# A change to a kernel

A Trainium2 kernel in Tile. Each change is traced through the code before it is run; then its result is given, and at the end why.

## The inputs

From the reference program:

~~~python
D_MODEL = 1024
BATCH = 1
SEQ = 2048
DEPTH = 1
CHUNK = 64
POOL_WIDTH = D_MODEL // 2
POOL_GROUPS = 4
POOL_GROUP_DIM = POOL_WIDTH // POOL_GROUPS
POOL_WINDOWS = (2, 4, 8, 16)
CONV_WIDTH = D_MODEL // 2
CONV_K = 31
D_FF = 4 * D_MODEL
IN_COLS = POOL_WIDTH + 2 * CONV_WIDTH + 2 * D_MODEL
EPS = 1e-6
kernel_name = "hybrid_pool_conformer_conv_gated_block"
_drawn_inputs = setup_inputs
def setup_inputs(seed: int = 0) -> dict:
    key = jax.random.key(seed)
    ks = jax.random.split(key, 20)
    L, D = DEPTH, D_MODEL
    nrm = lambda k, shape, fan_in: jax.random.normal(k, shape, jnp.float32) * (fan_in ** -0.5)
    gain = lambda k, shape: 1.0 + 0.05 * jax.random.normal(k, shape, jnp.float32)
    return {
        "x": jax.random.normal(ks[0], (BATCH, SEQ, D), jnp.float32),
        "norm_mix_pre": gain(ks[1], (L, D)),
        "w_in": nrm(ks[2], (L, D, IN_COLS), D),
        "pool_w": nrm(ks[3], (L, POOL_GROUPS, POOL_GROUP_DIM, POOL_GROUP_DIM), POOL_GROUP_DIM),
        "pool_scale": gain(ks[4], (L, POOL_WIDTH)),
        "w_pool_out": nrm(ks[5], (L, POOL_WIDTH, D), POOL_WIDTH),
        "conv_w": nrm(ks[6], (L, CONV_K, CONV_WIDTH), CONV_K),
        "conv_b": 0.02 * jax.random.normal(ks[7], (L, CONV_WIDTH), jnp.float32),
        "conv_ln_g": gain(ks[8], (L, CONV_WIDTH)),
        "conv_ln_b": 0.02 * jax.random.normal(ks[9], (L, CONV_WIDTH), jnp.float32),
        "w_conv_out": nrm(ks[10], (L, CONV_WIDTH, D), CONV_WIDTH),
        "w_o": nrm(ks[11], (L, D, D), D),
        "norm_mix_post": gain(ks[12], (L, D)),
        "norm_mlp_pre": gain(ks[13], (L, D)),
        "w_up": nrm(ks[14], (L, D, D_FF), D),
        "w_down": nrm(ks[15], (L, D_FF, D), D_FF),
        "norm_mlp_post": gain(ks[16], (L, D)),
    }
def setup_inputs(seed=0):
    import zlib
    import numpy as np
    out = dict(_drawn_inputs(seed))
    spreads = {}
    factors = {'conv_b': 3.583, 'conv_ln_b': 6.818}
    for name, (base, spread) in spreads.items():
        noise = np.random.default_rng([zlib.crc32(name.encode()), seed]).standard_normal(out[name].shape)
        drawn = base * np.exp(spread * noise) if base else spread * noise
        out[name] = __import__('jax').numpy.asarray(drawn.astype(out[name].dtype))
    for name, factor in factors.items():
        out[name] = (out[name] * factor).astype(out[name].dtype)
    return out
~~~

## The kernel

This version passes the check below.

~~~python
from contextlib import ExitStack
import concourse.bass as bass
import concourse.tile as tile
from concourse import mybir
from concourse._compat import with_exitstack
from concourse.masks import make_identity
F32 = mybir.dt.float32
F32R = mybir.dt.float32r
I32 = mybir.dt.int32
AF = mybir.ActivationFunctionType
ALU = mybir.AluOpType
NOSYNC = mybir.DependencyInfo(mybir.DependencyClass.NoSync, mybir.DependencyReason.SCHED_ONLY)
P = 128
D = 1024
SEQ = 2048
T = 512
NB = SEQ // T
DC = D // P
CW = 512
CC = CW // P
TAPS = 31
DFF = 4096
WINDOWS = (2, 4, 8, 16)
HALO = 16
EPS = 1e-6
AHEAD = 150
URGENT = 1000
MAGIC = float(0x5F3759DF)
C_PRE = 0
C_PSC = 8
C_CB = 12
C_LG = 16
C_LB = 20
C_POST = 24
C_MPRE = 32
C_MPOST = 40
C_CNT = 48
C_CW = C_CNT + 4 * HALO
NCONST = C_CW + CC * TAPS
def f32(ap):
    return ap.bitcast(F32)
@with_exitstack
def block_kernel(
    ctx: ExitStack,
    tc: tile.TileContext,
    xt: bass.AP,
    w_in: bass.AP,
    w_pool: bass.AP,
    w_po: bass.AP,
    w_co: bass.AP,
    w_o: bass.AP,
    w_up: bass.AP,
    w_down: bass.AP,
    params: bass.AP,
    out: bass.AP,
):
    nc = tc.nc
    def pool(name, bufs, **kw):
        return ctx.enter_context(tc.tile_pool(name=name, bufs=bufs, **kw))
    PS = dict(space=bass.MemoryType.PSUM)
    p_const = pool("const", 1)
    p_a = pool("pa", 16)
    p_b = pool("pb", 16)
    p_x = pool("px", 16)
    p_acc = pool("pacc", 8)
    p_yz = pool("pyz", 9)
    p_tr = pool("ptr", 5)
    p_sg = pool("psg", 3)
    p_u = pool("pu", 2)
    p_s = pool("psc", 2)
    p_ss = pool("pss", 2)
    p_r = pool("prr", 2)
    p_sm = pool("psm", 4)
    p_wr = pool("pwr", 2)
    p_wh = pool("pwh", 3)
    p_wl = pool("pwl", 3)
    ps_mm = pool("psmm", 5, **PS)
    ps_st = pool("psst", 1, **PS)
    ps_rb = pool("psrb", 2, **PS)
    seq = [0]
    def nm(s):
        seq[0] += 1
        return f"{s}_{seq[0]}"
    def mk(pl, tag, dt=F32, shape=(P, T)):
        return pl.tile(list(shape), dt, tag=tag, name=nm(tag))
    cst = p_const.tile([P, NCONST], F32, tag="cst", name="cst")
    nc.sync.dma_start(cst, params)
    ident = p_const.tile([P, P], F32, tag="ident", name="ident")
    make_identity(nc, ident)
    ones = p_const.tile([P, P], F32, tag="ones", name="ones")
    nc.gpsimd.memset(ones, 1.0)
    inv_d = p_const.tile([P, 1], F32, tag="invd", name="inv_d")
    nc.gpsimd.memset(inv_d, 1.0 / D)
    inv_c = p_const.tile([P, 1], F32, tag="invc", name="inv_c")
    nc.gpsimd.memset(inv_c, 1.0 / CW)
    mean_c = p_const.tile([P, P], F32, tag="meanc", name="mean_c")
    nc.gpsimd.memset(mean_c, 1.0 / CW)
    v = [p_const.tile([P, TAPS - 1 + T], F32, tag=f"v{c}", name=f"v{c}") for c in range(CC)]
    uh = [p_const.tile([P, HALO], F32, tag=f"uh{c}", name=f"uh{c}") for c in range(CC)]
    for c in range(CC):
        nc.gpsimd.memset(v[c][:, : TAPS - 1], 0.0)
        nc.gpsimd.memset(uh[c], 0.0)
    def col(i):
        return cst[:, i : i + 1]
    def load_w(src, n=D):
        with tc.high_priority(offset=AHEAD):
            raw = mk(p_wr, "wr", F32, (P, D))
            hi = mk(p_wh, "wh", F32R, (P, D))
            lo = mk(p_wl, "wl", F32R, (P, D))
            nc.sync.dma_start(raw[:, :n], src)
            nc.scalar.copy(hi[:, :n], raw[:, :n])
            nc.vector.tensor_tensor(lo[:, :n], raw[:, :n], f32(hi[:, :n]), op=ALU.subtract)
        return hi, lo
    def product(w, at, rhs, lab="mm", c0=0, c1=T):
        ps = ps_mm.tile([P, T], F32, tag="mm", name=nm(lab))
        n = len(rhs)
        order = [(0, k, p) for k in range(n - 1) for p in (0, 1)]
        order += [(1, k, 0) for k in range(n - 1)]
        order += [(0, n - 1, 0), (0, n - 1, 1), (1, n - 1, 0)]
        for i, (wp, k, xp) in enumerate(order):
            nc.tensor.matmul(
                ps[:, c0:c1],
                w[wp][:, (at + k) * P : (at + k + 1) * P],
                rhs[k][xp][:, c0:c1],
                start=(i == 0),
                stop=(i == len(order) - 1),
            )
        return ps[:, c0:c1]
    def split(src, pl, tag):
        hi = mk(pl, tag, F32R)
        lo = mk(pl, tag, F32R)
        nc.scalar.copy(hi, src)
        i = nc.vector.tensor_tensor(lo, src, f32(hi), op=ALU.subtract)
        return (hi, lo), i
    def add_square(ss, src, first):
        if first:
            nc.scalar.activation(ss, src, AF.Square)
        else:
            sq = mk(p_tr, "tr")
            nc.scalar.activation(sq, src, AF.Square)
            nc.vector.tensor_tensor(ss, ss, sq, op=ALU.add)
    def inv_rms(ss, inv_n):
        with tc.high_priority(offset=URGENT):
            return inv_rms_(ss, inv_n)
    def inv_rms_(ss, inv_n):
        G = T // P
        st = mk(ps_st, "st", F32, (P, G))
        for g in range(G):
            nc.tensor.matmul(
                st[:, g : g + 1], ss[:, g * P : (g + 1) * P], inv_n, start=True, stop=True
            )
        a = mk(p_sm, "sa", F32, (P, G))
        nc.vector.tensor_scalar(a, st, EPS, None, op0=ALU.add)
        h = mk(p_sm, "sh", I32, (P, G))
        nc.vector.tensor_scalar(h, a.bitcast(I32), 1, None, op0=ALU.logical_shift_right)
        y = mk(p_sm, "sy", I32, (P, G))
        nc.vector.tensor_scalar(y, h, -1.0, MAGIC, op0=ALU.mult, op1=ALU.add)
        y = f32(y)
        for _ in range(3):
            t = mk(p_sm, "s1", F32, (P, G))
            nc.vector.tensor_tensor(t, y, y, op=ALU.mult)
            t2 = mk(p_sm, "s2", F32, (P, G))
            nc.vector.scalar_tensor_tensor(t2, t, -0.5, a, op0=ALU.mult, op1=ALU.mult)
            y2 = mk(p_sm, "sy", F32, (P, G))
            nc.vector.scalar_tensor_tensor(y2, t2, 1.5, y, op0=ALU.add, op1=ALU.mult)
            y = y2
        dg = mk(p_tr, "tr")
        nc.vector.tensor_tensor(
            dg.rearrange("p (g q) -> p g q", g=G),
            ident.unsqueeze(1).to_broadcast([P, G, P]),
            y.unsqueeze(2).to_broadcast([P, G, P]),
            op=ALU.mult,
        )
        rb = mk(ps_rb, "rb")
        nc.tensor.matmul(rb, ones, dg, start=True, stop=True)
        return rb
    def load_x(b):
        x = []
        for c in range(DC):
            t = mk(p_x, "x")
            nc.sync.dma_start(t, xt[b, :, c * T : (c + 1) * T])
            x.append(t)
        return x
    def norm_in(x):
        ss = mk(p_ss, "ss")
        for c in range(DC):
            add_square(ss, x[c], c == 0)
        rb = inv_rms(ss, inv_d)
        r = mk(p_r, "r")
        nc.scalar.copy(r, rb)
        return r
    def normed(x, r, gain, pl, tag, after=None):
        h = []
        for c in range(DC):
            t = mk(p_tr, "tr")
            i = nc.vector.scalar_tensor_tensor(t, x[c], col(gain + c), r, op0=ALU.mult, op1=ALU.mult)
            if after is not None:
                tc.add_manual_dep(i.ins, after, NOSYNC, reason="slots")
            hc, _ = split(t, pl, tag)
            h.append(hc)
        return h
    def glu(h, first):
        for c in range(CC):
            if not first:
                nc.vector.tensor_copy(v[c][:, : TAPS - 1], v[c][:, T:])
            w = load_w(w_in[12 - CC + c])
            pg = product(w, 0, h, 'glug')
            sg = mk(p_sg, "sg")
            nc.scalar.activation(sg, pg, AF.Sigmoid)
            w = load_w(w_in[4 + c])
            pa = product(w, 0, h, 'glua')
            nc.vector.tensor_tensor(v[c][:, TAPS - 1 :], pa, sg, op=ALU.mult)
    def conv_steps(z):
        y = []
        for c in range(CC):
            acc = mk(p_yz, "yz")
            y.append(acc)
            for k in range(TAPS):
                wk = col(C_CW + c * TAPS + k)
                if k == 0:
                    nc.vector.tensor_scalar(
                        acc, v[c][:, :T], wk, col(C_CB + c), op0=ALU.mult, op1=ALU.add
                    )
                else:
                    nc.vector.scalar_tensor_tensor(
                        acc, v[c][:, k : k + T], wk, acc, op0=ALU.mult, op1=ALU.add
                    )
                yield
        sm = mk(p_ss, "ss")
        nc.vector.tensor_tensor(sm, y[0], y[1], op=ALU.add)
        for c in range(2, CC):
            nc.vector.tensor_tensor(sm, sm, y[c], op=ALU.add)
        mu = mk(ps_rb, "rb")
        nc.tensor.matmul(mu, mean_c, sm, start=True, stop=True)
        yield
        ss = mk(p_ss, "ss")
        for c in range(CC):
            nc.vector.tensor_tensor(y[c], y[c], mu, op=ALU.subtract)
            add_square(ss, y[c], c == 0)
            yield
        rb = inv_rms(ss, inv_c)
        yield
        for c in range(CC):
            nc.vector.tensor_tensor(y[c], y[c], rb, op=ALU.mult)
            sg = mk(p_tr, "tr")
            nc.scalar.activation(sg, y[c], AF.Sigmoid, scale=col(C_LG + c), bias=col(C_LB + c))
            ln = mk(p_tr, "tr")
            nc.scalar.activation(ln, y[c], AF.Identity, scale=col(C_LG + c), bias=col(C_LB + c))
            nc.vector.tensor_tensor(y[c], ln, sg, op=ALU.mult)
            zc, _ = split(y[c], p_yz, "yz")
            z.append(zc)
            yield
    def pooled(g, ps, first):
        w = WINDOWS[g]
        u = mk(p_u, "u", F32, (P, HALO + T))
        nc.vector.tensor_copy(u[:, :HALO], uh[g])
        nc.scalar.copy(u[:, HALO:], ps)
        nc.vector.tensor_copy(uh[g], u[:, T:])
        s, m = u, 1
        while m < w:
            lo = HALO - (w - 2 * m)
            s2 = mk(p_s, "s", F32, (P, HALO + T))
            nc.vector.tensor_tensor(
                s2[:, lo:], s[:, lo:], s[:, lo - m : HALO + T - m], op=ALU.add
            )
            s, m = s2, 2 * m
        if first:
            nc.vector.tensor_tensor(
                s[:, HALO : HALO + w],
                s[:, HALO : HALO + w],
                cst[:, C_CNT + g * HALO : C_CNT + g * HALO + w],
                op=ALU.mult,
            )
        t = mk(p_tr, "tr")
        nc.vector.scalar_tensor_tensor(
            t, s[:, HALO:], 1.0 / w, u[:, HALO:], op0=ALU.mult, op1=ALU.subtract
        )
        return t
    def mixer(b, h, z, pl, tag, bg):
        pw = load_w(w_pool, CW)
        pin = []
        for g in range(CC):
            ps = product(load_w(w_in[g]), 0, h, 'pool')
            t = pooled(g, ps, b == 0)
            pin.append(split(t, pl, tag)[0])
            bg(7)
        mixed = []
        ma = []
        def mix(g):
            ps = product(pw, g, [pin[g]], 'mix')
            hi, lo = mk(pl, tag, F32R), mk(pl, tag, F32R)
            nc.scalar.activation(hi, ps, AF.Copy, scale=col(C_PSC + g))
            nc.vector.scalar_tensor_tensor(
                lo, ps, col(C_PSC + g), f32(hi), op0=ALU.mult, op1=ALU.subtract
            )
            mixed.append((hi, lo))
        wpo = wco = None
        sgs = {}
        LAG = 2
        for m in range(DC + LAG):
            if m < DC:
                pg = product(load_w(w_in[12 + m]), 0, h, "ga")
                sg = mk(p_sg, "sg")
                nc.scalar.activation(sg, pg, AF.Sigmoid)
                sgs[m] = sg
            if m == LAG - 1:
                for g in range(CC):
                    mix(g)
            m -= LAG
            if m < 0:
                continue
            if m % 2 == 0:
                wpo = load_w(w_po[m // 2])
            pa = product(wpo, CC * (m % 2), mixed, "A")
            t = mk(p_acc, "acc")
            nc.vector.tensor_tensor(t, pa, sgs.pop(m), op=ALU.mult)
            ma.append(t)
            bg(14)
        bg(1000)
        merged = []
        last = None
        for m in range(DC):
            pg = product(load_w(w_in[20 + m]), 0, h, 'gb')
            sg = mk(p_tr, "tr")
            nc.scalar.activation(sg, pg, AF.Sigmoid)
            if m % 2 == 0:
                wco = load_w(w_co[m // 2])
            pb = product(wco, CC * (m % 2), z, 'B')
            nc.vector.tensor_tensor(sg, pb, sg, op=ALU.mult)
            nc.vector.tensor_tensor(sg, sg, ma[m], op=ALU.add)
            hl, last = split(sg, pl, tag)
            merged.append(hl)
        return merged, last.ins.name
    def out_proj(merged):
        o = []
        ss = mk(p_ss, "ss")
        for m in range(DC):
            ps = product(load_w(w_o[m]), 0, merged, 'wo')
            t = mk(p_acc, "acc")
            nc.scalar.copy(t, ps)
            add_square(ss, ps, m == 0)
            o.append(t)
        return o, ss
    def residual(x, o, ss, gain):
        rb = inv_rms(ss, inv_d)
        for m in range(DC):
            nc.vector.scalar_tensor_tensor(o[m], o[m], col(gain + m), rb, op0=ALU.mult, op1=ALU.mult)
            nc.vector.tensor_tensor(x[m], x[m], o[m], op=ALU.add)
            yield m
    def mlp(h2, pl, tag, bg, at_end):
        acc = []
        ss = None
        name = None
        for q in range(4):
            f = []
            for j in range(8):
                ps = product(load_w(w_up[8 * q + j]), 0, h2, 'up')
                t = mk(p_tr, "tr")
                nc.scalar.activation(t, ps, AF.Relu)
                nc.scalar.activation(t, t, AF.Square)
                hl, last = split(t, pl, tag)
                name = last.ins.name
                f.append(hl)
                bg(3)
            if q == 3:
                at_end(name)
                ss = mk(p_ss, "ss")
            for m in range(DC):
                ps = product(load_w(w_down[8 * q + m]), 0, f, 'down')
                if q == 0:
                    t = mk(p_acc, "acc")
                    acc.append(t)
                    nc.scalar.copy(t, ps)
                else:
                    nc.vector.tensor_tensor(acc[m], acc[m], ps, op=ALU.add)
                if q == 3:
                    add_square(ss, acc[m], m == 0)
                bg(3)
        return acc, ss
    A, B = (p_a, "a"), (p_b, "b")
    x = load_x(0)
    r = norm_in(x)
    h = normed(x, r, C_PRE, *A)
    glu(h, True)
    z = []
    conv = conv_steps(z)
    def bg(n):
        for _ in range(n):
            if next(conv, 0) == 0:
                break
    for b in range(NB):
        z_now = z
        merged, name = mixer(b, h, z_now, *B, bg)
        if b + 1 < NB:
            xn = load_x(b + 1)
            rn = norm_in(xn)
            hg = normed(xn, rn, C_PRE, *A, after=name)
        o, ss = out_proj(merged)
        if b + 1 < NB:
            glu(hg, False)
            z = []
            conv = conv_steps(z)
        ss2 = mk(p_ss, "ss")
        for m in residual(x, o, ss, C_POST):
            add_square(ss2, x[m], m == 0)
        h2 = normed(x, inv_rms(ss2, inv_d), C_MPRE, *B)
        nxt = []
        def at_end(name):
            if b + 1 < NB:
                nxt.extend(normed(xn, rn, C_PRE, *B, after=name))
        acc, ss = mlp(h2, *A, bg, at_end)
        bg(1000)
        for m in residual(x, acc, ss, C_MPOST):
            nc.sync.dma_start(out[b, :, m * T : (m + 1) * T], x[m])
        if b + 1 < NB:
            x, h = xn, nxt
        A, B = B, A
def kernel(**inputs):
    import numpy as np
    import concourse.bacc as bacc
    from concourse.bass_utils import run_bass_kernel_spmd
    g = {k: np.asarray(a)[0] for k, a in inputs.items()}
    def tiles(w):
        k, m = w.shape
        return w.reshape(k // P, P, m // P, P).transpose(2, 1, 0, 3)
    def pairs(w):
        return tiles(w).reshape(4, 2, P, 4, P).transpose(0, 2, 1, 3, 4)
    def cols(w):
        return w.reshape(-1, P).T
    counts = np.stack(
        [w / np.minimum(np.arange(1, HALO + 1, dtype=np.float32), w) for w in WINDOWS]
    ).astype(np.float32)
    params = np.concatenate(
        [
            cols(g["norm_mix_pre"]),
            cols(g["pool_scale"]),
            cols(g["conv_b"]),
            cols(g["conv_ln_g"]),
            cols(g["conv_ln_b"]),
            cols(g["norm_mix_post"]),
            cols(g["norm_mlp_pre"]),
            cols(g["norm_mlp_post"]),
            np.broadcast_to(counts.reshape(1, -1), (P, 4 * HALO)),
            g["conv_w"].reshape(TAPS, CC, P).transpose(2, 1, 0).reshape(P, CC * TAPS),
        ],
        axis=1,
    )
    arrays = {
        "xt": g["x"].reshape(NB, T, DC, P).transpose(0, 3, 2, 1).reshape(NB, P, DC * T),
        "w_in": tiles(g["w_in"]).reshape(28, P, D),
        "w_pool": g["pool_w"].transpose(1, 0, 2).reshape(P, CW),
        "w_po": pairs(g["w_pool_out"]).reshape(4, P, D),
        "w_co": pairs(g["w_conv_out"]).reshape(4, P, D),
        "w_o": tiles(g["w_o"]).reshape(8, P, D),
        "w_up": tiles(g["w_up"]).reshape(32, P, D),
        "w_down": np.stack([tiles(w) for w in g["w_down"].reshape(4, D, D)]).reshape(32, P, D),
        "params": params,
    }
    arrays = {k: np.ascontiguousarray(a) for k, a in arrays.items()}
    nc = bacc.Bacc("TRN2", target_bir_lowering=False, num_devices=1)
    args = [nc.dram_tensor(k, a.shape, F32, kind="ExternalInput").ap() for k, a in arrays.items()]
    args.append(nc.dram_tensor("out", (NB, P, DC * T), F32, kind="ExternalOutput").ap())
    with tile.TileContext(nc) as tc:
        block_kernel(tc, *args)
    r = run_bass_kernel_spmd(nc, [arrays], core_ids=[0])
    y = np.asarray(r.results[0]["out"]).reshape(NB, P, DC, T)
    return y.transpose(0, 3, 2, 1).reshape(1, SEQ, D)
~~~

## The check

Each version is built for the chip and then run in the instruction-level simulator with its race detector on. The run must end, and the outputs must be finite and agree with the reference within bounds. A version can fail by a data race, a semaphore race, a deadlock, NaN or inf, wrong values, a read of memory that it has not written, or a refusal by the build. The simulator fills memory that was never written with NaN and refuses most reads of bytes that still belong to an earlier tile. Tile gives a tile its slot at its first write; tiles of one tag take their slots in the order in which the code first writes them, while other ready work may be reordered; a deadlock over slots is found when the kernel is built.

## Change 1, to the kernel above

~~~diff
--- before.py
+++ after.py
@@ -87,14 +87,14 @@
     nc.sync.dma_start(cst, params)
     ident = p_const.tile([P, P], F32, tag="ident", name="ident")
     make_identity(nc, ident)
-    ones = p_const.tile([P, P], F32, tag="ones", name="ones")
-    nc.gpsimd.memset(ones, 1.0)
+    ones = p_const.tile([P, P], F32R, tag="ones", name="ones")
+    nc.gpsimd.memset(f32(ones), 1.0)
     inv_d = p_const.tile([P, 1], F32, tag="invd", name="inv_d")
     nc.gpsimd.memset(inv_d, 1.0 / D)
     inv_c = p_const.tile([P, 1], F32, tag="invc", name="inv_c")
     nc.gpsimd.memset(inv_c, 1.0 / CW)
-    mean_c = p_const.tile([P, P], F32, tag="meanc", name="mean_c")
-    nc.gpsimd.memset(mean_c, 1.0 / CW)
+    mean_c = p_const.tile([P, P], F32R, tag="meanc", name="mean_c")
+    nc.gpsimd.memset(f32(mean_c), 1.0 / CW)
     v = [p_const.tile([P, TAPS - 1 + T], F32, tag=f"v{c}", name=f"v{c}") for c in range(CC)]
     uh = [p_const.tile([P, HALO], F32, tag=f"uh{c}", name=f"uh{c}") for c in range(CC)]
     for c in range(CC):
@@ -132,47 +132,57 @@
         nc.scalar.copy(hi, src)
         i = nc.vector.tensor_tensor(lo, src, f32(hi), op=ALU.subtract)
         return (hi, lo), i
-    def add_square(ss, src, first):
+    def add_square(ss, src, first, c0=0, c1=T):
         if first:
-            nc.scalar.activation(ss, src, AF.Square)
+            nc.scalar.activation(ss[:, c0:c1], src, AF.Square)
         else:
-            sq = mk(p_tr, "tr")
+            sq = mk(p_tr, "tr")[:, c0:c1]
             nc.scalar.activation(sq, src, AF.Square)
-            nc.vector.tensor_tensor(ss, ss, sq, op=ALU.add)
-    def inv_rms(ss, inv_n):
+            nc.vector.tensor_tensor(ss[:, c0:c1], ss[:, c0:c1], sq, op=ALU.add)
+    def inv_rms(ss, inv_n, c0=0, c1=T):
         with tc.high_priority(offset=URGENT):
-            return inv_rms_(ss, inv_n)
-    def inv_rms_(ss, inv_n):
-        G = T // P
+            return inv_rms_(ss, inv_n, c0, c1)
+    def inv_rms_(ss, inv_n, c0, c1):
+        G = (c1 - c0) // P
         st = mk(ps_st, "st", F32, (P, G))
         for g in range(G):
             nc.tensor.matmul(
-                st[:, g : g + 1], ss[:, g * P : (g + 1) * P], inv_n, start=True, stop=True
-            )
-        a = mk(p_sm, "sa", F32, (P, G))
+                st[:, g : g + 1],
+                ss[:, c0 + g * P : c0 + (g + 1) * P],
+                inv_n,
+                start=True,
+                stop=True,
+            )
+        def sm(tag, dt=F32):
+            return mk(p_sm, tag, dt, (P, T // P))[:, :G]
+        a = sm("sa")
         nc.vector.tensor_scalar(a, st, EPS, None, op0=ALU.add)
-        h = mk(p_sm, "sh", I32, (P, G))
+        h = sm("sh", I32)
         nc.vector.tensor_scalar(h, a.bitcast(I32), 1, None, op0=ALU.logical_shift_right)
-        y = mk(p_sm, "sy", I32, (P, G))
+        y = sm("sy", I32)
         nc.vector.tensor_scalar(y, h, -1.0, MAGIC, op0=ALU.mult, op1=ALU.add)
         y = f32(y)
         for _ in range(3):
-            t = mk(p_sm, "s1", F32, (P, G))
+            t = sm("s1")
             nc.vector.tensor_tensor(t, y, y, op=ALU.mult)
-            t2 = mk(p_sm, "s2", F32, (P, G))
+            t2 = sm("s2")
             nc.vector.scalar_tensor_tensor(t2, t, -0.5, a, op0=ALU.mult, op1=ALU.mult)
-            y2 = mk(p_sm, "sy", F32, (P, G))
+            y2 = sm("sy")
             nc.vector.scalar_tensor_tensor(y2, t2, 1.5, y, op0=ALU.add, op1=ALU.mult)
             y = y2
-        dg = mk(p_tr, "tr")
-        nc.vector.tensor_tensor(
-            dg.rearrange("p (g q) -> p g q", g=G),
-            ident.unsqueeze(1).to_broadcast([P, G, P]),
-            y.unsqueeze(2).to_broadcast([P, G, P]),
-            op=ALU.mult,
-        )
-        rb = mk(ps_rb, "rb")
-        nc.tensor.matmul(rb, ones, dg, start=True, stop=True)
+        yh, yl = sm("sp", F32R), sm("sq", F32R)
+        nc.vector.tensor_copy(yh, y)
+        nc.vector.tensor_tensor(yl, y, f32(yh), op=ALU.subtract)
+        rb = mk(ps_rb, "rb")[:, c0:c1]
+        for i, part in enumerate((yh, yl)):
+            dg = mk(p_tr, "tr", F32R)[:, : c1 - c0]
+            nc.vector.tensor_tensor(
+                dg.rearrange("p (g q) -> p g q", g=G),
+                ident.unsqueeze(1).to_broadcast([P, G, P]),
+                f32(part).unsqueeze(2).to_broadcast([P, G, P]),
+                op=ALU.mult,
+            )
+            nc.tensor.matmul(rb, ones, dg, start=(i == 0), stop=(i == 1))
         return rb
     def load_x(b):
         x = []
@@ -189,26 +199,45 @@
         r = mk(p_r, "r")
         nc.scalar.copy(r, rb)
         return r
-    def normed(x, r, gain, pl, tag, after=None):
+    def normed(x, r, gain, pl, tag, after=None, h=None, c0=0, c1=T):
+        if h is None:
+            h = []
+        for c in range(DC):
+            if len(h) == c:
+                h.append((mk(pl, tag, F32R), mk(pl, tag, F32R)))
+            hi, lo = (a[:, c0:c1] for a in h[c])
+            t = mk(p_tr, "tr")[:, c0:c1]
+            i = nc.vector.scalar_tensor_tensor(
+                t, x[c][:, c0:c1], col(gain + c), r, op0=ALU.mult, op1=ALU.mult
+            )
+            if after is not None:
+                tc.add_manual_dep(i.ins, after, NOSYNC, reason="slots")
+            nc.scalar.copy(hi, t)
+            nc.vector.tensor_tensor(lo, t, f32(hi), op=ALU.subtract)
+        return h
+    def scaled(x, gain, pl, tag):
         h = []
         for c in range(DC):
-            t = mk(p_tr, "tr")
-            i = nc.vector.scalar_tensor_tensor(t, x[c], col(gain + c), r, op0=ALU.mult, op1=ALU.mult)
-            if after is not None:
-                tc.add_manual_dep(i.ins, after, NOSYNC, reason="slots")
-            hc, _ = split(t, pl, tag)
-            h.append(hc)
+            hi, lo = mk(pl, tag, F32R), mk(pl, tag, F32R)
+            nc.scalar.activation(hi, x[c], AF.Copy, scale=col(gain + c))
+            nc.vector.scalar_tensor_tensor(
+                lo, x[c], col(gain + c), f32(hi), op0=ALU.mult, op1=ALU.subtract
+            )
+            h.append((hi, lo))
         return h
-    def glu(h, first):
+    def glu(h, r=None):
         for c in range(CC):
-            if not first:
+            if r is None:
                 nc.vector.tensor_copy(v[c][:, : TAPS - 1], v[c][:, T:])
-            w = load_w(w_in[12 - CC + c])
-            pg = product(w, 0, h, 'glug')
+            pg = product(load_w(w_in[12 - CC + c]), 0, h, "glug")
             sg = mk(p_sg, "sg")
-            nc.scalar.activation(sg, pg, AF.Sigmoid)
-            w = load_w(w_in[4 + c])
-            pa = product(w, 0, h, 'glua')
+            if r is None:
+                nc.scalar.activation(sg, pg, AF.Sigmoid)
+            else:
+                nc.vector.tensor_tensor(sg, pg, r, op=ALU.mult)
+                nc.scalar.activation(sg, sg, AF.Sigmoid)
+                nc.vector.tensor_tensor(sg, sg, r, op=ALU.mult)
+            pa = product(load_w(w_in[4 + c]), 0, h, "glua")
             nc.vector.tensor_tensor(v[c][:, TAPS - 1 :], pa, sg, op=ALU.mult)
     def conv_steps(z):
         y = []
@@ -230,8 +259,11 @@
         nc.vector.tensor_tensor(sm, y[0], y[1], op=ALU.add)
         for c in range(2, CC):
             nc.vector.tensor_tensor(sm, sm, y[c], op=ALU.add)
-        mu = mk(ps_rb, "rb")
-        nc.tensor.matmul(mu, mean_c, sm, start=True, stop=True)
+        with tc.high_priority(offset=URGENT):
+            (sh, sl), _ = split(sm, p_tr, "tr")
+            mu = mk(ps_rb, "rb")
+            nc.tensor.matmul(mu, mean_c, sh, start=True, stop=False)
+            nc.tensor.matmul(mu, mean_c, sl, start=False, stop=True)
         yield
         ss = mk(p_ss, "ss")
         for c in range(CC):
@@ -316,72 +348,92 @@
             nc.vector.tensor_tensor(t, pa, sgs.pop(m), op=ALU.mult)
             ma.append(t)
             bg(14)
-        bg(1000)
         merged = []
         last = None
+        def gate_b(m, pl, tag):
+            pg = product(load_w(w_in[20 + m]), 0, h, "gb")
+            sg = mk(pl, tag)
+            nc.scalar.activation(sg, pg, AF.Sigmoid)
+            return sg
+        if b == 0:
+            sgs = {m: gate_b(m, p_x, "x") for m in range(DC)}
+        bg(1000)
         for m in range(DC):
-            pg = product(load_w(w_in[20 + m]), 0, h, 'gb')
-            sg = mk(p_tr, "tr")
-            nc.scalar.activation(sg, pg, AF.Sigmoid)
+            sg = sgs.pop(m) if b == 0 else gate_b(m, p_sg, "sg")
             if m % 2 == 0:
                 wco = load_w(w_co[m // 2])
-            pb = product(wco, CC * (m % 2), z, 'B')
+            pb = product(wco, CC * (m % 2), z, "B")
             nc.vector.tensor_tensor(sg, pb, sg, op=ALU.mult)
             nc.vector.tensor_tensor(sg, sg, ma[m], op=ALU.add)
             hl, last = split(sg, pl, tag)
             merged.append(hl)
         return merged, last.ins.name
-    def out_proj(merged):
-        o = []
-        ss = mk(p_ss, "ss")
+    def out_proj(merged, o, ss, c0=0, c1=T):
         for m in range(DC):
-            ps = product(load_w(w_o[m]), 0, merged, 'wo')
-            t = mk(p_acc, "acc")
-            nc.scalar.copy(t, ps)
-            add_square(ss, ps, m == 0)
-            o.append(t)
-        return o, ss
-    def residual(x, o, ss, gain):
-        rb = inv_rms(ss, inv_d)
+            ps = product(load_w(w_o[m]), 0, merged, "wo", c0, c1)
+            if len(o) == m:
+                o.append(mk(p_acc, "acc"))
+            nc.scalar.copy(o[m][:, c0:c1], ps)
+            add_square(ss, ps, m == 0, c0, c1)
+    def residual(x, o, ss, gain, c0=0, c1=T):
+        rb = inv_rms(ss, inv_d, c0, c1)
         for m in range(DC):
-            nc.vector.scalar_tensor_tensor(o[m], o[m], col(gain + m), rb, op0=ALU.mult, op1=ALU.mult)
-            nc.vector.tensor_tensor(x[m], x[m], o[m], op=ALU.add)
+            om, xm = o[m][:, c0:c1], x[m][:, c0:c1]
+            nc.vector.scalar_tensor_tensor(om, om, col(gain + m), rb, op0=ALU.mult, op1=ALU.mult)
+            nc.vector.tensor_tensor(xm, xm, om, op=ALU.add)
             yield m
-    def mlp(h2, pl, tag, bg, at_end):
+    def mlp_input(x, o, ss, h2, pl, tag, c0=0, c1=T):
+        ss2 = mk(p_ss, "ss")
+        for m in residual(x, o, ss, C_POST, c0, c1):
+            add_square(ss2, x[m][:, c0:c1], m == 0, c0, c1)
+        normed(x, inv_rms(ss2, inv_d, c0, c1), C_MPRE, pl, tag, h=h2, c0=c0, c1=c1)
+    HALVES = ((0, T // 2), (T // 2, T))
+    def mlp(h2, x, pl, tag, bg, at_end, last, ready, store):
         acc = []
-        ss = None
-        name = None
+        NJ = 3
         for q in range(4):
-            f = []
-            for j in range(8):
-                ps = product(load_w(w_up[8 * q + j]), 0, h2, 'up')
-                t = mk(p_tr, "tr")
+            f = [(mk(pl, tag, F32R), mk(pl, tag, F32R)) for _ in range(8)]
+            split_in = last and q == 0
+            jobs = [(j, 0, T) for j in range(8)]
+            ws = {}
+            if split_in:
+                jobs = [(j, *cs) for cs in HALVES for j in range(NJ)] + jobs[NJ:]
+            for j, c0, c1 in jobs:
+                if split_in and j == 0:
+                    ready(c0, c1)
+                if j not in ws:
+                    ws[j] = load_w(w_up[8 * q + j])
+                ps = product(ws[j], 0, h2, "up", c0, c1)
+                t = mk(p_tr, "tr")[:, c0:c1]
+                hi, lo = (a[:, c0:c1] for a in f[j])
                 nc.scalar.activation(t, ps, AF.Relu)
                 nc.scalar.activation(t, t, AF.Square)
-                hl, last = split(t, pl, tag)
-                name = last.ins.name
-                f.append(hl)
+                nc.scalar.copy(hi, t)
+                i = nc.vector.tensor_tensor(lo, t, f32(hi), op=ALU.subtract)
                 bg(3)
             if q == 3:
-                at_end(name)
+                at_end(i.ins.name)
                 ss = mk(p_ss, "ss")
-            for m in range(DC):
-                ps = product(load_w(w_down[8 * q + m]), 0, f, 'down')
-                if q == 0:
-                    t = mk(p_acc, "acc")
-                    acc.append(t)
-                    nc.scalar.copy(t, ps)
-                else:
-                    nc.vector.tensor_tensor(acc[m], acc[m], ps, op=ALU.add)
+            for c0, c1 in HALVES if last and q == 3 else ((0, T),):
+                for m in range(DC):
+                    ps = product(load_w(w_down[8 * q + m]), 0, f, "down", c0, c1)
+                    if q == 0:
+                        acc.append(mk(p_acc, "acc"))
+                        nc.scalar.copy(acc[m], ps)
+                    else:
+                        am = acc[m][:, c0:c1]
+                        nc.vector.tensor_tensor(am, am, ps, op=ALU.add)
+                        if q == 3:
+                            add_square(ss, am, m == 0, c0, c1)
+                    bg(3)
                 if q == 3:
-                    add_square(ss, acc[m], m == 0)
-                bg(3)
-        return acc, ss
+                    store(acc, ss, c0, c1)
     A, B = (p_a, "a"), (p_b, "b")
     x = load_x(0)
+    h = scaled(x, C_PRE, *B)
     r = norm_in(x)
+    glu(h, r)
     h = normed(x, r, C_PRE, *A)
-    glu(h, True)
     z = []
     conv = conv_steps(z)
     def bg(n):
@@ -389,30 +441,37 @@
             if next(conv, 0) == 0:
                 break
     for b in range(NB):
-        z_now = z
-        merged, name = mixer(b, h, z_now, *B, bg)
-        if b + 1 < NB:
+        last = b + 1 == NB
+        merged, name = mixer(b, h, z, *B, bg)
+        o, h2, nxt = [], [], []
+        ss = mk(p_ss, "ss")
+        if last:
+            def ready(c0, c1):
+                out_proj(merged, o, ss, c0, c1)
+                mlp_input(x, o, ss, h2, *B, c0, c1)
+        else:
             xn = load_x(b + 1)
             rn = norm_in(xn)
             hg = normed(xn, rn, C_PRE, *A, after=name)
-        o, ss = out_proj(merged)
-        if b + 1 < NB:
-            glu(hg, False)
+            out_proj(merged, o, ss)
+            glu(hg)
             z = []
             conv = conv_steps(z)
-        ss2 = mk(p_ss, "ss")
-        for m in residual(x, o, ss, C_POST):
-            add_square(ss2, x[m], m == 0)
-        h2 = normed(x, inv_rms(ss2, inv_d), C_MPRE, *B)
-        nxt = []
+            mlp_input(x, o, ss, h2, *B)
+            ready = None
         def at_end(name):
-            if b + 1 < NB:
+            if not last:
                 nxt.extend(normed(xn, rn, C_PRE, *B, after=name))
-        acc, ss = mlp(h2, *A, bg, at_end)
+        def store(acc, ss, c0, c1):
+            for m in residual(x, acc, ss, C_MPOST, c0, c1):
+                nc.sync.dma_start(out[b, :, m * T + c0 : m * T + c1], x[m][:, c0:c1])
+        if last:
+            ready(*HALVES[0])
+            ready(*HALVES[1])
+            ready = lambda c0, c1: None
+        mlp(h2, x, *A, bg, at_end, last, ready, store)
         bg(1000)
-        for m in residual(x, acc, ss, C_MPOST):
-            nc.sync.dma_start(out[b, :, m * T : (m + 1) * T], x[m])
-        if b + 1 < NB:
+        if not last:
             x, h = xn, nxt
         A, B = B, A
 def kernel(**inputs):
~~~

### Trace

1. The hunks, in the diff's order.
- `ones` and `mean_c` become F32R and are memset through `f32(...)`.
- `add_square`, `inv_rms` and `inv_rms_` take a column range. Scratch becomes [P, 4] tiles sliced to `:G`, with new tags `sp` and `sq`. The broadcast becomes two F32R matmuls into `rb`, each with its own `tr` tile.
- `normed` takes `h, c0, c1` and creates its tiles lazily. `scaled` is new. `glu` takes `r`.
- `conv_steps` splits `sm` into two `tr` tiles and sums two matmuls into `mu`.
- `mixer` gets `gate_b`, with eight gates in tag `x` at b = 0 and in `sg` otherwise.
- `out_proj`, `residual` and `mlp` take column halves. `mlp_input`, `HALVES`, `ready` and `store` are new.
- The top level runs `scaled` and `glu(h, r)` first. In the last block it calls `ready` for both halves before `mlp`.

2. Is the two-matmul broadcast right? `yh` is the rounded `y` and `yl` the remainder. Each `dg` is a diagonal of `part` times the 0/1 `ident`. `start=(i == 0), stop=(i == 1)` makes one accumulation group, and the PSUM page of the Trainium skill says a group's first matmul clears the bits and later ones add. With c0=256, c1=512: G=2, `dg` has 256 columns, and `rb` is columns 256 to 511 of a one-bank tile. The result is ones × diag(yh + yl), as before. The `mu` sum has the same form, with 1/512 exact in any binary format.

3. Are the constants written under the name that is read? `nc.gpsimd.memset(f32(ones), 1.0)` fills all 128 × 128 words of the same tile. The producer writes an F32 view while the matmul reads F32R. The values 1 and 1/512 need no rounding; whether a builder check objects to the view is not on the printed lines, so some doubt stays.

4. Does the first block's `glu` without the norm still give the same values? `scaled` holds x·gain, so `pg * r` is the normed product. `sg` becomes sigmoid(pg·r)·r, and `pa * sg` gives pa·r·sigmoid. That matches. With `r` given, the halo copy is skipped and the first 30 columns of `v` are the memset zeros.

5. Do `scaled` tiles in B collide with the mixer's B tiles? `scaled` fills 16 slots, which `glu` reads last. The mixer's `pin` follows in code and waits for those reads, and `glu` needs nothing from `pin`. The second `h` is in A. No cycle.

6. Do the gates in tag `x` fit? x(0) takes 8 slots and the gates take 8. `load_x(1)` comes after the merge loop, whose splits are the last reads of the gates. 16 slots suffice. At b = 1 and later the gates use `sg`, 3 slots, one tile per m after every lagged `sgs.pop(m)`; that is free.

7. Do the weights fit in the split `mlp` of the last block? Jobs at q = 0 are (0,h0), (1,h0), (2,h0), (0,h1), (1,h1), (2,h1), then 3 to 7. `ws[0..2]` hold all 3 slots of `wh` and `wl` across the two halves. A load between them would block, but `ready` inside is `lambda c0, c1: None` by then, and `ws[3]` is loaded only after job (2,h1). That closes.

8. Do the `ss` slots (2) hold in the last block? `ss` lives through both halves, and half 0's `ss2` is released after its `inv_rms`, before half 1's `ss2` is written. Conv is exhausted by the `bg(1000)` in the mixer. Two slots suffice, provided half 0's `inv_rms` can run, and it needs only half 0 of `ss2`.

9. Which tiles does `ready(0, 256)` leave live in B? At b = 3 `mixer(b, h, z, *B, bg)` returns `merged`: eight (hi, lo) pairs from `split(sg, pl, tag)` in B, 16 tiles, with `bufs` 16. Thus every B slot belongs to `merged`. `ready` runs `out_proj(merged, o, ss, 0, 256)` and then `mlp_input(x, o, ss, h2, *B, 0, 256)`. The latter calls `normed(..., h=h2)`, whose `h.append((mk(pl, tag, F32R), mk(pl, tag, F32R)))` asks for 16 more B tiles. Their first writes are `nc.scalar.copy(hi, t)` and the subtraction into `lo`, in half 0.
After that, `ready(256, 512)` runs `out_proj(merged, o, ss, 256, 512)`, which reads all 16 `merged` tiles again, in every m: `rhs[k][xp][:, c0:c1]` for k = 0 to 7. So the first `h2` hi in half 0 waits for a slot that is freed only after the half 1 matmuls of m = 7. In the old order, and in blocks 0 to 2, the whole `out_proj` precedes any `h2` write.

10. Can reordering rescue it, with half 1's `out_proj` running ahead while the `h2` writes wait? Its matmuls depend on `merged`, on weights and on a `mm` bank, none of which depends on `h2`. Each `ps` must be drained, though: `nc.scalar.copy(o[m][:, c0:c1], ps)` and `add_square(ss, ps, m == 0, c0, c1)`. For m = 0 the square goes straight into `ss`, so that bank is freed. For m = 1 to 7, `sq = mk(p_tr, "tr")[:, c0:c1]` must take a `tr` slot.

11. What holds `tr`, 5 slots? In code order, half 0's `normed` first writes eight `t` tiles of tag `tr`, one per c. Each is released only after its `copy(hi, t)` and the subtraction into `lo`. Those wait for B slots, all taken. So t0 to t4 occupy the five slots and t5 waits. Tiles of one tag are first written in code order, so half 1's `sq` for m = 1 stands behind t5, t6 and t7, and behind nothing that can move.

12. Follow the banks. `psmm` has 5 slots. Half 1's m = 0 drains; m = 1 to 5 compute and keep their five banks, since their squares cannot start; m = 6 gets no bank. Products m = 6 and m = 7 read `merged[0..7]`, so none of the 16 tiles is released. The cycle is: h2 hi (c = 0) needs a B slot; the B slot needs the m = 7 product; that needs a `mm` bank; the bank needs the square for m = 1; the square needs a `tr` slot; the slot needs t0 released; t0 needs h2 hi written. No work outside it can free a link: the last block has no next load or conv, and the `mlp` writes come later and need `h2`.

13. Does high priority alter this? `inv_rms` of half 0 only brings `rb` earlier, and its two `dg` tiles precede the `t` tiles in code. Half 1's `inv_rms` needs its complete sums. Neither breaks the cycle.

14. The remaining places: `store` writes columns c0 to c1 of each chunk of `out`, disjoint and complete. In `mlp` the `f` tiles of A are filled by both halves before `w_down` reads them. These close, but they come after the block.

15. Weighing: the F32 view on the memset is a possible refusal with no printed line behind it. The slot cycle of steps 9 to 12 stands under the rule that one tag is first written in code order, on every schedule, and it would be met while the kernel is built. The forecast is a deadlock over slots in the last block, between `merged` and `h2` in pool B, closed through `tr` and `mm`.

Verdict before the run: it deadlocks (chance of passing: 4 in 100).

### Result

The version deadlocked.

~~~text
DeadlockException: Deadlock detected!
Tile wo_3111_16146 (needed by I-16147, InstMatmult from kernel.py::121) is waiting for a slot of tag 'mm' of pool 'psmm' (bufs=5); all of that tag's slots are held by wo_3086_15971, wo_3091_16006, wo_3096_16041, wo_3101_16076, wo_3106_16111.
Tile a_3055_15884 (needed by I-15888, InstTensorCopy from kernel.py::215) is waiting for a slot of tag 'a' of pool 'pa' (bufs=16); all of that tag's slots are held by a_2896_15096, a_2897_15097, a_2904_15148, a_2905_15149, a_2915_15206, a_2916_15207, a_2923_15258, a_2924_15259, a_2934_15316, a_2935_15317, a_2942_15368, a_2943_15369, a_2953_15426, a_2954_15427, a_2961_15478, a_2962_15479.
Tile wh_3192_16410 (needed by I-16413, InstTensorCopy from kernel.py::111) is waiting for a slot of tag 'wh' of pool 'pwh' (bufs=3); all of that tag's slots are held by wh_3109_16141, wh_3114_16176, wh_3187_16374.
Tile wr_3207_16571 (needed by I-16574, InstDMACopy from kernel.py::110) is waiting for a slot of tag 'wr' of pool 'pwr' (bufs=2); all of that tag's slots are held by wr_3191_16409, wr_3196_16445.
Tile tr_3072_15916 (needed by I-15917, InstTensorScalarPtr from kernel.py::210) is waiting for a slot of tag 'tr' of pool 'ptr' (bufs=5); all of that tag's slots are held by tr_3057_15886, tr_3060_15892, tr_3063_15898, tr_3066_15904, tr_3069_15910.
If the tiles on a line above must be live at the same time, raise bufs= for their tag or give some of them another tag.
  line 522, in kernel: with tile.TileContext(nc) as tc:
~~~

## Trying a fix

Steps 9 to 12 found it: `a_3055` is the first `h2` tile, blocked by the 16 `merged` tiles in `pa`; `tr_3072` waits behind five `t` tiles, and `wo_3111` lacks an `mm` bank. A repair must write every half 1 square before `normed` writes `t`.

~~~diff
--- before.py
+++ after.py
@@ -447,6 +447,7 @@
         ss = mk(p_ss, "ss")
         if last:
+            for c0, c1 in HALVES:
+                out_proj(merged, o, ss, c0, c1)
             def ready(c0, c1):
-                out_proj(merged, o, ss, c0, c1)
                 mlp_input(x, o, ss, h2, *B, c0, c1)
         else:
~~~

All `tr` squares of both `out_proj` halves now precede the eight `t` tiles, so the `mm` banks drain, `merged` frees its 16 slots and `h2` can be written. `ss` and one `ss2` fit two slots. The halves of the norm and of `mlp` remain. The hidden risks are the F32 view on the F32R constants and the never yet scheduled last `mlp`, whose three held weights fit the three slots. Both weigh little. Chance of passing: 87 in 100.

The patched version passed the check.

The run confirms that the order closes the ring, and the patch cures the fault; it was not run on a chip. "A repair must write every half 1 square" is too strong: `h2` in `*A`, with `f` in B, would likely also do, not run. What is given up: half 0's `dg` tiles now follow half 1's squares in `tr`, so that norm's broadcast comes after the first writes of those squares. `ready` stays.

## Why change 1 failed

The deciding rule is the check's: a tile gets its slot at its first write, and tiles of one tag are first written in code order. Before the change, one `out_proj` call wrote all its `tr` squares and read all of `merged` ahead of `normed`. No `h2` write could then stand in front of a square that a later read of `merged` depended on.

On a chip. The build stops while the instructions are being ordered, so no program exists and nothing reaches a chip.

The trace in hindsight. The forecast was right, and by the real cause; steps 9 to 12 decided it, and they hold. Step 8 misplaces one point without effect: block 3's conv is already used up in block 2, whose `mlp` calls `bg(3)` 64 times and is followed by `bg(1000)`, so the `bg(1000)` in block 3's mixer finds nothing left. Step 3's doubt about the F32 view of `ones` and `mean_c` is settled for this check: the patched version keeps those lines and passes. The verdict did not rest on it. The closings that steps 7, 8 and 14 expected in the last block also came true in that run.

To carry over. When a stage is split into halves and the next stage's first half is placed before its second half, check whether the outputs of that first half take slots from the pool whose tiles the second half still reads. Then follow the shared scratch tag in code order to see whether the second half can drain.
